# A change to a kernel

A Trainium2 kernel in raw Bass. Each change is traced through the code before it is run; then its result is given, and at the end why.

## The inputs

From the reference program:

~~~python
D_MODEL = 1024
BATCH = 1
SEQ = 1024
DEPTH = 1
DA_HEADS = 4
DA_HEAD_DIM = 64
DA_V_DIM = 2 * DA_HEAD_DIM
DA_QK_WIDTH = DA_HEADS * 2 * DA_HEAD_DIM
DA_WIDTH = DA_HEADS * DA_V_DIM
Q_BLOCK = 128
HB_HEADS = 4
HB_HEAD_DIM = 64
HB_WIDTH = HB_HEADS * HB_HEAD_DIM
MAX_NEG_LOGIT = 80.0
GC_HEADS = 4
GC_KEY_DIM = 32
GC_VAL_DIM = 64
GC_KEY_WIDTH = GC_HEADS * GC_KEY_DIM
GC_WIDTH = GC_HEADS * GC_VAL_DIM
GC_GATE_RANK = 16
GC_GATE_NORMALIZER = 16.0
CHUNK = 64
N_BRANCH = 3
D_FF = 4 * D_MODEL
N_MOD = 6
EPS = 1e-6
IN_SIZES = (DA_QK_WIDTH, DA_QK_WIDTH, DA_WIDTH,
            HB_WIDTH, HB_WIDTH, HB_WIDTH, HB_WIDTH, HB_WIDTH,
            GC_KEY_WIDTH, GC_KEY_WIDTH, GC_WIDTH, GC_WIDTH,
            GC_GATE_RANK, GC_GATE_RANK,
            N_BRANCH * D_MODEL)
D_IN = (2 * DA_QK_WIDTH + DA_WIDTH + 5 * HB_WIDTH + 2 * GC_KEY_WIDTH + 2 * GC_WIDTH
        + 2 * GC_GATE_RANK + N_BRANCH * D_MODEL)
DEPTH_2 = 2
HEAD_DIM = 64
ROPE_THETA = 500000.0
GRID_W = 64
def setup_inputs(seed=0):
    out = dict(first_inputs(seed))
    for name, value in second_inputs(seed + 1).items():
        if name != "x":
            out[name + "_2"] = value
    return out
def setup_inputs(seed=0):
    import zlib
    import numpy as np
    out = dict(_drawn_inputs(seed))
    spreads = {}
    factors = {'diff_subln_g': 4.325,
     'hgrn_norm_g': 4.165,
     'gla_gate_b': 4.848,
     'gla_norm_g': 4.706,
     'norm_mix_2': 2.85,
     'even_gmlp_norm_2': 4.384,
     'even_b_spatial_2': 4.292,
     'odd_cq_norm_2': 8.0,
     'odd_ckv_norm_2': 8.0,
     'odd_dq_norm_2': 8.0,
     'odd_dk_norm_2': 8.0,
     'final_norm_2': 2.837}
    for name, (base, spread) in spreads.items():
        noise = np.random.default_rng([zlib.crc32(name.encode()), seed]).standard_normal(out[name].shape)
        drawn = base * np.exp(spread * noise) if base else spread * noise
        out[name] = __import__('jax').numpy.asarray(drawn.astype(out[name].dtype))
    for name, factor in factors.items():
        out[name] = (out[name] * factor).astype(out[name].dtype)
    return out
~~~

## The kernel

This version passes the check below. Parts that the changes do not touch are left out, as marked.

~~~python
import concourse.bass as bass
from concourse import mybir
from concourse.alu_op_type import AluOpType as ALU
from contextlib import ExitStack
import numpy as np
F32 = mybir.dt.float32
F32R = mybir.dt.float32r
U32 = mybir.dt.uint32
U8 = mybir.dt.uint8
ACT = mybir.ActivationFunctionType
AX = mybir.AxisListType
P = 128
S = 1024
D = 1024
NT = S // P
KD = D // P
HALF = 512
# ... lines 18 to 21 left out
LOWEST = -3.0e38
class Stage:
    def __init__(self, nc, name):
        self.nc, self.name, self.ctx, self.sems = nc, name, ExitStack(), []
# ... lines 26 to 31 left out
    def sb(self, name, shape, dt=F32):
        return self.ctx.enter_context(self.nc.sbuf_tensor(f"{self.name}_{name}", shape, dt))
    def ps(self, name, shape):
        return self.ctx.enter_context(self.nc.psum_tensor(f"{self.name}_{name}", shape, F32))
    def sem(self, name):
        self.sems.append(self.nc.alloc_semaphore(f"{self.name}_{name}"))
        return self.sems[-1]
    def block(self):
        return self.ctx.enter_context(self.nc.Block())
class Steps:
    def __init__(self, eng, sem):
        self.eng, self.sem, self.n, self.base = eng, sem, 0, 0
    def __call__(self, ins):
        ins.then_inc(self.sem, 1)
        self.n += 1
        self.eng.wait_ge(self.sem, self.base + self.n)
    def turn(self, i, per):
        self.start, self.per, self.base = self.n, per, i * per
    def turned(self, turns):
        assert self.n - self.start == self.per, (self.n - self.start, self.per)
        self.n, self.base = self.start + self.per * turns, 0
# ... lines 53 to 64 left out
        first, self.used = self.used, self.used + count
# ... lines 66 to 92 left out
def twin_buffer(nc, ctx, name, shape):
    with nc.sbuf_tensor(f"{name}_r", shape, F32R) as reduced:
        pass
    return ctx.enter_context(nc.sbuf_tensor(name, shape, F32)), reduced
# ... lines 97 to 107 left out
        first = m["ring"].take(NCH)
# ... lines 109 to 111 left out
        bias, mod = st.sb("bias", [P, NCH, HALF]), st.sb("mod", [P, NCH, HALF])
# ... lines 113 to 115 left out
        out, TP = st.ps("out", [P, 2, HALF]), st.ps("tp", [P, 2, KD, P])
# ... lines 117 to 122 left out
        block = st.block()
        NORMED = {4: (0,), 5: (1, 2), 6: (3,), 7: (4, 5), 8: (6,), 9: (7,)}
        flat = mod[:, :, :].rearrange("p c n -> p (c n)")
        shift, scale = flat[:, 0:D], flat[:, D:2 * D]
# ... lines 127 to 129 left out
        def _(sp):
            for t in range(NT):
                sp.dma_start(x[:, t, :], m["x"][t * P:(t + 1) * P, :]).then_inc(x_in[t], 16)
            m["ring"].feed(sp)
        @block.gpsimd
        def _(pool):
            pool.dma_start(ccol[:], m["c_col"]).then_inc(loaded, 16)
            pool.dma_start(g[:], m["norm_mix_g"]).then_inc(loaded, 16)
            pool.dma_start(m["ident"][:], m["ident_dram"]).then_inc(m["ident_in"], 16)
            pool.memset(bias[:, :, :].rearrange("p c n -> p (c n)"), 0.0).then_inc(zeroed, 1)
            pool.wait_ge(zeroed, 1)
            pool.dma_start(bias[0:1, :, :].rearrange("p c n -> p (c n)"), m["ada_b"][0:1, :]).then_inc(bias_in, 16)
            for c in range(4, NCH, 2):
                pool.wait_ge(added, c + 2)
                pool.dma_start(m["mod"][0:1, c * HALF:(c + 2) * HALF], flat[0:1, c * HALF:(c + 2) * HALF])\
                    .then_inc(stored, 16)
            pool.wait_ge(stored, 16 * (NCH - 4) // 2)
# ... lines 147 to 220 left out
def norm_stage(nc, m, name, src, gain, out=None):
    with Stage(nc, name) as st:
        turned, K2 = out is None, KD // 2
        x, g, junk = st.sb("x", [P, NT, D]), st.sb("gain", [P, D]), st.sb("junk", [P, D])
        ss, rs = st.sb("ss", [P, NT]), st.sb("rs", [P, NT])
        TP = st.ps("tp", [P, 2, KD, P])
        gain_in, squared, mean_in, root, h_ready, turned_up, act_took, dve_took, stored, stepped = (
            st.sem(s) for s in ("gain_in", "squared", "mean_in", "root", "h_ready", "turned_up", "act_took", "dve_took",
                                "stored", "stepped"))
        x_in = [st.sem(f"x_in{t}") for t in range(NT)]
        block = st.block()
        @block.sync
        def _(sp):
            for t in range(NT):
                sp.dma_start(x[:, t, :], src[t * P:(t + 1) * P, :]).then_inc(x_in[t], 16)
                if t == 0:
                    sp.dma_start(g[:], gain).then_inc(gain_in, 16)
            m["ring"].feed(sp)
            if out is not None:
                for t in range(NT):
                    sp.wait_ge(h_ready, t + 1)
                    sp.dma_start(out[t * P:(t + 1) * P, :], x[:, t, :]).then_inc(stored, 16)
                sp.wait_ge(stored, 16 * NT)
# ... lines 244 to 273 left out
                    dve.tensor_copy(m["hT"][:, K2:KD, (t - 3) * P:(t - 2) * P], TP[:, (t - 3) % 2, K2:KD, :])\
# ... lines 275 to 277 left out
            def _(pe):
                for t in range(NT):
                    pe.wait_ge(h_ready, t + 1)
                    if t >= 2:
                        pe.wait_ge(act_took, t - 1)
                        pe.wait_ge(dve_took, t - 1)
                    for k in range(KD):
                        ins = pe.transpose(TP[:, t % 2, k, :], x[:, t, k * P:(k + 1) * P], m["ident"][:])
                    ins.then_inc(turned_up, 1)
# ... lines 287 to 305 left out
    def __init__(self, st, units, maps, scale, bias=None):
        self.units, self.maps, self.scale, self.bias = units, maps, scale, bias
        self.n_sc = 2 * maps
        self.S = st.ps("scores", [P, 4, HALF])
        self.TP = st.ps("turned", [P, NT, P])
        self.O = st.ps("outs", [P, 2, HALF])
        self.sc = st.sb("sc", [P, self.n_sc, S])
        self.pT = st.sb("pT", [P, 2, NT, P])
# ... lines 314 to 319 left out
            st.sem(x) for x in ("scored", "s_free", "shifted", "exped", "mixed", "turned_p", "tp_free",
                                "sc_free", "evacuated", "pv_done", "out_done"))
# ... lines 322 to 387 left out
    def dve(self, dve, i, step, out, bias=None, minus_lam=None):
# ... lines 389 to 427 left out
def turn_over(pe, psum, src, ident, done, free, tiles=range(KD)):
# ... lines 429 to 434 left out
def take_turned(act, psum, dst, done, free, tiles=range(KD)):
# ... lines 436 to 441 left out
        even = kind == "even"
        NS, WIDE, NB = (6, 3 * P, 2) if even else (2, 3 * P + 64, 3)
        N, SIZE, HEADS = NS * NT, KD * WIDE, 2 * NB
# ... lines 445 to 451 left out
        A, TP = st.ps("acc", [P, 4, HALF]), st.ps("tp", [P, 2, HALF])
        (par_in, h_split, w_split, done, x_in, x_ready, xt_done, y_in, root_in, root, stepped) = (
            st.sem(s_) for s_ in ("par_in", "h_split", "w_split", "done", "x_in", "x_ready", "xt_done", "y_in",
                                  "root_in", "root", "stepped"))
# ... lines 456 to 469 left out
        LOADS = 1 if even else 3
        block = st.block()
# ... lines 472 to 596 left out
        N = 2 * NT
        first = m["ring"].take(1)
# ... lines 599 to 601 left out
        low = buf[:, slots[3], 0:NT * LOW].rearrange("p (t c) -> p t c", c=LOW)
# ... lines 603 to 616 left out
        A, TP, CT = st.ps("acc", [P, 4, HALF]), st.ps("tp", [P, 2, HALF]), st.ps("ct", [P, 2, HALF])
# ... lines 618 to 635 left out
        block = st.block()
# ... lines 637 to 781 left out
                dve.tensor_tensor(h_low[:, :, toks], m["hT"][:, :, toks], h_high[:, :, toks].bitcast(F32), ALU.subtract)\
# ... lines 783 to 854 left out
def mla_gemm_stage(nc, m, slot):
    with Stage(nc, "mla_gemm") as st:
        G, W, WH, RO = 4, 96, 320, 32
        N = 2 * NT
# ... lines 859 to 865 left out
        A, TP = st.ps("acc", [P, 4, HALF]), st.ps("tp", [P, 2, 2 * G, P])
        par_in, done, x_in, x_ready, xt_done, y_in, stepped = (
            st.sem(s_) for s_ in ("par_in", "done", "x_in", "x_ready", "xt_done", "y_in", "stepped"))
        v_stored = [st.sem(f"v_stored{b}") for b in range(3)]
        y_stored = [st.sem(f"y_stored{b}") for b in range(2)]
        block = st.block()
        @block.sync
        def _(sp):
            sp.dma_start(cos[:], m["cos_mla"]).then_inc(par_in, 16)
            sp.dma_start(sin[:], m["sin_mla"]).then_inc(par_in, 16)
# ... lines 876 to 918 left out
        def _(act):
            for n in range(N + 1):
# ... lines 921 to 932 left out
                if n >= 1:
# ... lines 934 to 937 left out
                    act.activation(y[:, i % 2, :, :], TP[0:W, i % 2, :, :], ACT.Copy).then_inc(y_in, 1)
        @block.vector
        def _(dve):
            step = Steps(dve, stepped)
            dve.wait_ge(par_in, 32)
            for n in range(N):
# ... lines 944 to 946 left out
                c4, s4 = (u[:, t * 16:(t + 1) * 16].unsqueeze(1).to_broadcast([P, G, 16]) for u in (cos, sin))
                tm = [tmp[:, j, :].rearrange("p (h c) -> p h c", c=16) for j in range(4)]
                rope(step, dve, q[:, :, 64:80], q[:, :, 80:96], c4, s4, tm)
                step(dve.tensor_copy(k[:, :, 64:96], keep_rope[:, t, :].unsqueeze(1).to_broadcast([P, G, RO])))
# ... lines 951 to 958 stand in the diff
            qk, qk_low, qk_high = (t_.rearrange("p b (h a s) -> p b h a s", h=2, a=2)[0:96] for t_ in (
                m["ring"].buf[:, 0:2, :], m["ring"].buf_r[:, 0:2, :], m["ring"].buf_r[:, 2:4, :]))
        else:
            qk, qk_low = twin_buffer(nc, st.ctx, f"{kind}_qk", [P, 2, 2, S])
            qk_high = st.sb("qk_high", [P, 2, 2, S], F32R)
        VW = 64 if kind == "gqa" else P
# ... lines 965 to 971 stand in the diff
        SA = st.ps("scores", [P, 4, HALF])
        TP = st.ps("turned", [P, 2, 4, P])
        OR = st.ps("outs", [P, 2, HALF])
        (table_in, high, low, scored, shifted, exped, t_done, ev_act, ev_dve, inverse, wide, r_done, r_in, pv_done,
         normed) = (
            st.sem(x) for x in ("table_in", "high", "low", "scored", "shifted", "exped", "t_done", "ev_act", "ev_dve",
# ... lines 978 to 998 stand in the diff
                else:
                    for what, of in ((0, 16 + 3 * (p // 2) + p % 2), (1, 16 + 3 * (p // 2) + 2)):
                        sp.dma_start(qk[:, b, what, :], m["qkT"][of, :, :]).then_inc(qk_in[b], 16)
                if p >= 2:
                    sp.wait_ge(pv_done, NT * (p - 1))
                c = HALF + 64 * (p // 2) if kind == "gqa" else P * p
                sp.dma_start(v[:, b, :, :], m["v"][:, c:c + VW].rearrange("(t p) c -> p t c", p=P))\
                  .then_inc(v_in[b], 16)
                if p == 1 and not mla:
                    m["ring"].feed(sp)
        @block.tensor
        def _(pe):
            for n in range(-1, N + 1):
                if n + 1 < N:
                    p, qb = divmod(n + 1, NT)
                    b = p % 2
                    if qb == 0:
                        pe.wait_ge(low, p + 1)
                    if n >= 0:
                        pe.wait_ge(shifted, 2 * (n + 1))
                    toks = slice(qb * P, (qb + 1) * P)
                    if mla:
                        for hd in range(2):
                            for half in range(2):
                                cols = slice(half * HALF, (half + 1) * HALF)
# ... lines 1024 to 1027 left out
                    else:
                        qh, kh = qk_high[:, b, 0, toks], qk_high[:, b, 1, :]
                        ql, kl = qk_low[:, b, 0, toks], qk_low[:, b, 1, :]
                        passes = ((qh, kh), (qh, kl), (ql, kh))
                        for half in range(2):
                            cols = slice(half * HALF, (half + 1) * HALF)
# ... lines 1034 to 1040 left out
                def turn(hd):
                    u = 2 * n + hd
                    pe.wait_ge(exped, u + 1)
                    for half in range(2):
                        if u >= 1:
                            pe.wait_ge((ev_act, ev_dve)[half], u)
                        for k in range(4):
                            kb = 4 * half + k
                            ins = pe.transpose(TP[:, half, k, :], sc[:, u % 3, kb * P:(kb + 1) * P], m["ident"][:])
                        ins.then_inc(t_done, 1)
# ... lines 1051 to 1074 left out
        def _(act):
# ... lines 1076 to 1080 left out
            def exp(u):
                act.wait_ge(shifted, u + 1)
                act.activation(sc[:, u % 3, :], sc[:, u % 3, :], ACT.Exp, bias=nm[:, u % 4:u % 4 + 1], scale=-1.0,
                               accum_out=rs[:, u % 8:u % 8 + 1]).then_inc(exped, 1)
            for n in range(-1, N + 1):
                if n == -1 or (n % NT == 5 and n // NT + 1 < PAIRS):
# ... lines 1087 to 1090 left out
                    act.activation(qk_high[(slice(None), p % 2) + rest], qk[(slice(None), p % 2) + rest], ACT.Copy).then_inc(high, 1)
# ... lines 1092 to 1097 left out
                if 0 <= n < N:
# ... lines 1099 to 1102 left out
                    act.activation(rib[:, n % 2, :].rearrange("p (h c) -> p h c", h=2),
                                   ri[:, c:c + 2].unsqueeze(2).to_broadcast([P, 2, 64]), ACT.Copy).then_inc(wide, 1)
                if n + 1 < N:
                    exp(2 * n + 3)
                if n >= 1 and n % 2 == 0:
                    g = n // 2 - 1
                    act.wait_ge(pv_done, n)
                    if g >= 1:
                        act.wait_ge(normed, g)
# ... lines 1112 to 1131 stand in the diff
                if u >= 3:
                    dve.wait_ge(pv_done, (u - 3) // 2 + 1)
                dve.tensor_copy(pT[:, u % 3, 4:8, :], TP[:, 1, :, :]).then_inc(ev_dve, 1)
            for n in range(-1, N + 1):
                if n == -1 or (n % NT == 6 and n // NT + 1 < PAIRS):
                    p = n // NT + 1
                    dve.wait_ge(high, p + 1)
                    of = (slice(None), p % 2) + rest
                    dve.tensor_tensor(qk_low[of], qk[of], qk_high[of].bitcast(F32), ALU.subtract).then_inc(low, 1)
# ... lines 1141 to 1146 left out
                if 0 <= n < N:
                    dve.wait_ge(exped, 2 * n + 2)
                    c = 2 * (n % 4)
                    if n >= 4:
                        dve.wait_ge(wide, n - 3)
                    dve.reciprocal(ri[:, c:c + 2], rs[:, c:c + 2]).then_inc(inverse, 1)
                    take(2 * n + 1)
                if n >= 1 and n % 2 == 0:
                    g = n // 2 - 1
                    p, o = g // 4, (g % 4) * 2 * P
# ... lines 1157 to 1162 stand in the diff
        buf, buf_r = m["ring"].buf, m["ring"].buf_r
        w_high = st.sb("w_high", [P, 2, SLOT], F32R)
        o_high, o_low = st.sb("o_high", [P, KD, S], F32R), m["hT_r"]
        raw = st.sb("raw", [P, KEEP, 3, HALF])
        merged = m["oN"]
        tp = st.ps("tp", [P, 2, KD, P])
        U = st.ps("up", [P, 4, HALF])
        turned, o_cast, o_split, w_cast, w_split, u_done, u_free, sig_done, summed, stepped = (
            st.sem(x) for x in ("turned", "o_cast", "o_split", "w_cast", "w_split", "u_done", "u_free", "sig_done",
                                "summed", "stepped"))
        raw_in = [st.sem(f"raw_in{b}") for b in range(KEEP)]
        block = st.block()
        ROWS = (range(0, 4), range(4, 6), range(6, 8))
        HT, N = NT // 2, 2 * KD
# ... lines 1177 to 1182 left out
        def _(sp):
            for g in range(N):
                th, ct = unit(g)
                if g >= KEEP:
                    sp.wait_ge(summed, g - KEEP + 1)
                sp.dma_start(raw[:, g % KEEP, :, :], m["gates"].rearrange("(b c) p s -> p b c s", b=3)
                             [:, :, ct, th * HALF:(th + 1) * HALF]).then_inc(raw_in[g % KEEP], 16)
                if g == KEEP:
                    m["ring"].feed(sp)
        @block.tensor
        def _(pe):
            def turn(t):
                if t >= 2:
                    pe.wait_ge(o_split, t - 1)
                for k in range(KD):
                    ins = pe.transpose(tp[:, t % 2, k, :], m["oN"][:, t, k * P:(k + 1) * P], m["ident"][:])
                ins.then_inc(turned, 1)
# ... lines 1200 to 1225 left out
            def cast(ct):
                act.wait_ge(m["up_in"][ct // 4], 16)
                act.activation(chunk(w_high, ct), chunk(buf, ct), ACT.Copy).then_inc(w_cast, 1)
# ... lines 1229 to 1270 left out
def diff_gemm_stage(nc, m):
    with Stage(nc, "diff_gemm") as st:
        NS, N, KEEP = 5, 3 * NT, 3
        buf, buf_r = m["ring"].buf, m["ring"].buf_r
        h_high = buf_r[:, 2:4, :].rearrange("p a n -> p (a n)").rearrange("p (k s) -> p k s", k=KD)
        more, more_r = twin_buffer(nc, st.ctx, "diff_gemm_more", [P, 2, SLOT])
        raw = [t_[:, b, :] for t_ in (buf, more) for b in range(2)]
        low = [t_[:, b, :] for t_ in (buf_r, more_r) for b in range(2)]
# ... lines 1279 to 1281 left out
        A = st.ps("acc", [P, 4, HALF])
        w_cast, w_split, done, x_in = (st.sem(s_) for s_ in ("w_cast", "w_split", "done", "x_in"))
# ... lines 1284 to 1287 left out
        block = st.block()
# ... lines 1289 to 1297 left out
        def _(sp):
            src = m["w_diff"].rearrange("h p (k n) -> h p k n", k=KD)
            for s_ in range(1, NS):
                b = s_ % RING
                if s_ >= RING:
                    sp.wait_ge(done, LAST[s_ - RING])
                sp.dma_start(kn(of(raw, s_)), src[s_ - 1, :, :, 0:2 * P]).then_inc(w_in[b], 16)
        @block.gpsimd
        def _(pool):
            for n in range(N):
                pool.wait_ge(x_in, n + 1)
                if n < NT:
                    dst = m["v"][n * P:(n + 1) * P, 0:HALF]
                else:
                    what, half = divmod(n - NT, 2)
                    dst = m["qkT"][what, :, half * HALF:(half + 1) * HALF]
                pool.dma_start(dst, x[:, n % KEEP, :]).then_inc(stored[n % KEEP], 16)
            for b in range(KEEP):
                pool.wait_ge(stored[b], 16 * len(range(b, N, KEEP)))
# ... lines 1317 to 1357 left out
        def _(dve):
            def low_w(s_):
                dve.wait_ge(w_cast, s_ + 2)
                dve.tensor_tensor(of(low, s_), of(raw, s_), high(s_).bitcast(F32), ALU.subtract).then_inc(w_split, 1)
            for part in range(2):
                dve.wait_ge(w_cast, part + 1)
                dve.tensor_tensor(half_of(of(low, 0), part), half_of(of(raw, 0), part), half_of(high(0), part).bitcast(F32),
                                  ALU.subtract).then_inc(w_split, 1)
            for s_ in range(1, NS):
                low_w(s_)
def diff_stage(nc, m):
    with Stage(nc, "diff") as st:
        H, N = 4, 4 * NT
        qk, qk_low = twin_buffer(nc, st.ctx, "diff_qk", [P, 2, 2, S])
        qk_high = m["ring"].buf_r[:, 2, :].rearrange("p (b a s) -> p b a s", b=2, a=2)
        v = st.sb("v", [P, NT, HALF])
        sc = st.sb("sc", [P, 4, S])
        mixes = m["ring"].buf[:, 3, 0:2 * S].rearrange("p (b s) -> p b s", b=2)
        pT = st.sb("pT", [P, 2, NT, P])
        table = st.sb("table", [P, 2, 1920])
# ... lines 1378 to 1381 left out
        SA = st.ps("scores", [P, 4, HALF])
        TP = st.ps("turned", [P, 2, 4, P])
        O = st.ps("outs", [P, 2, HALF])
        (par_in, v_in, high, low, scored, shifted, exped, mixed, t_done, ev, pv_done, normed, root_in, root, stepped) = (
            st.sem(x) for x in ("par_in", "v_in", "high", "low", "scored", "shifted", "exped", "mixed", "t_done", "ev",
                                "pv_done", "normed", "root_in", "root", "stepped"))
        qk_in = [st.sem(f"qk_in{b}") for b in range(2)]
        table_in = [st.sem(f"table_in{b}") for b in range(2)]
        block = st.block()
# ... lines 1391 to 1455 left out
            def exp(u):
                act.wait_ge(shifted, u + 1)
                act.activation(sc[:, u % 4, :], sc[:, u % 4, :], ACT.Exp, bias=nm[:, u % 4:u % 4 + 1], scale=-1.0,
                               accum_out=rs[:, u % 8:u % 8 + 1]).then_inc(exped, 1)
# ... lines 1460 to 1528 left out
                    dve.tensor_scalar(m["oN"][:, w % NT, (w // NT) * P:(w // NT + 1) * P], O[:, w % 2, 0:P],
                                      ri[:, c:c + 1], None, ALU.mult).then_inc(normed, 1)
# ... lines 1531 to 1542 left out
def out_norm_stage(nc, m, name, src, gain, gate=None, scale=None, shift=None, turned=range(KD), keep=None, ahead=None, o_turned_in=None):
    with Stage(nc, name) as st:
        first = m["ring"].take(2)
# ... lines 1546 to 1553 left out
        sc, sh, gt = h[:, 1, :], st.sb("shift", [P, D]), st.sb("gate", [P, D])
        ss, rs = st.sb("ss", [P, NT]), st.sb("rs", [P, NT])
        TP, Y, TH = st.ps("tp", [P, 2, KD, P]), st.ps("y_ps", [P, 2, HALF]), st.ps("th", [P, KD, P])
# ... lines 1557 to 1566 left out
        block = st.block()
# ... lines 1568 to 1593 left out
        def _(pool):
            for t in range(NT):
                pool.wait_ge(added, 2 * t + 2)
                pool.dma_start(m["x1"][t * P:(t + 1) * P, :], x[:, t % KEEP, :]).then_inc(stored[t % KEEP], 16)
                if keep is not None:
                    pool.wait_ge(h_ready, t + 1)
                    pool.dma_start(keep[t * P:(t + 1) * P, :], h[:, t % 2, :]).then_inc(kept[t % 2], 16)
            for b in range(KEEP):
                pool.wait_ge(stored[b], 16 * len(range(b, NT, KEEP)))
            if keep is not None:
                for b in range(2):
                    pool.wait_ge(kept[b], 16 * NT // 2)
# ... lines 1606 to 1736 left out
def mlp_stage(nc, m):
    with Stage(nc, "mlp") as st:
# ... lines 1739 to 1754 left out
        Z, Y = st.ps("z", [P, 4, HALF]), st.ps("y_ps", [P, 4, HALF])
        TH = Z[:, :, :].rearrange("p (b a) n -> p b (a n)", b=2).rearrange("p b (k n) -> p b k n", n=P)
        x_in, h_split, w_split, z_done, z_free, r_free, u_in, y_done, y_free, stepped, added, stored = (
            st.sem(s) for s in ("x_in", "h_split", "w_split", "z_done", "z_free", "r_free", "u_in", "y_done",
# ... lines 1759 to 1770 stand in the diff
                sp.wait_ge(y_done, i * NY + NY)
                mlp_load(m, sp, 1, bass.ds(i * 2 + 3, 1))
            sp.wait_ge(z_done, TURNS * NZ)
            sp.dma_start(g_final, m["final_norm_g"]).then_inc(gains_in, 16)
            sp.dma_start(g_even, m["norm_mix_2_0"]).then_inc(gains_in, 16)
            m["ring"].feed(sp)
        @block.gpsimd
        def _(pool):
            for t in range(NT):
                pool.wait_ge(x1_ready, t + 1)
                pool.dma_start(m["x1"][t * P:(t + 1) * P, :], x[:, t, :]).then_inc(stored, 16)
            pool.wait_ge(stored, 16 * NT)
        @block.tensor
        def _(pe):
            pe.wait_ge(h_split, 1)
            def hidden(i):
                pe.wait_ge(w_split, i * 2 + 1)
                for n in range(NZ):
# ... lines 1789 to 1791 left out
                    for k in range(KD):
                        cols, toks = slice(f * P, (f + 1) * P), slice(th * HALF, (th + 1) * HALF)
# ... lines 1794 to 1797 left out
            def output(i, n, half, t):
                if n >= 4:
                    pe.wait_ge(y_free, i * NY + (n - 3))
                for k in range(F):
# ... lines 1802 to 1805 left out
                    toks, cols = slice(t * P, (t + 1) * P), slice(half * HALF, (half + 1) * HALF)
# ... lines 1807 to 1932 left out
        first = m["ring"].take(1)
# ... lines 1934 to 1939 left out
        par_in, z_done, z_free, root_in, root, v_ready, mixed, gated, stepped = (
            st.sem(s) for s in ("par_in", "z_done", "z_free", "root_in", "root", "v_ready", "mixed", "gated",
                                "stepped"))
        block = st.block()
        @block.sync
        def _(sp):
            for t, src in ((gn, m["even_gmlp_norm_2"]), (ws, m["w_spatial"]), (bs, m["b_spatial"])):
                sp.dma_start(t[:], src).then_inc(par_in, 16)
            m["ring"].feed(sp)
# ... lines 1949 to 1967 left out
        def _(act):
            for t in range(NT):
                act.wait_ge(z_done, t + 1)
                act.activation(z[:, t, :], Z[:, t % 4, :], ACT.Gelu_apprx_tanh).then_inc(z_free, 1)
            m["ring"].release(act)
            act.wait_ge(root_in, 1)
            act.activation(ss[:, :, :], ss[:, :, :], ACT.Sqrt).then_inc(root, 1)
# ... lines 1975 to 1990 left out
                dve.scalar_tensor_tensor(m["oN"][:, :, 768 + g * C:768 + (g + 1) * C],
                                         M[:, g % 2, :].rearrange("p (t c) -> p t c", c=C), bs[:, g:g + 1], u,
                                         ALU.add, ALU.mult).then_inc(gated, 1)
# ... lines 1994 to 2572 left out
def moe_stage(nc, m, layer):
    with Stage(nc, f"moe{layer}") as st:
# ... lines 2575 to 2615 left out
        def _(sp):
            sp.dma_start(wr[:].rearrange("p k n -> p (k n)"), (m["w_router_0"], m["w_router_1"])[layer]).then_inc(wr_in, 16)
            m["ring"].feed(sp)
# ... lines 2619 to 2720 left out
            def cast(i, n):
                m["ring"].wait(act, first + n, i, SLOTS)
                act.activation(w_high[n % RING], buf[:, (first + n) % RING, :], ACT.Copy).then_inc(w_cast, 1)
# ... lines 2724 to 2779 left out
        def _(dve):
# ... lines 2781 to 2847 left out
            def body(i, more):
                for j in range(EJ):
# ... lines 2850 to 2860 left out
                    if after:
                        low_x(i, j + 2, 1)
                        low(i, 3 * j + 6)
            per_turn(dve, TURNS, body)
def build_program(nc, m, out):
    with ExitStack() as ctx:
        m["mod"] = nc.dram_tensor("mod_rows", (1, 6 * D), F32, kind="Internal").ap()
        m["x1"] = nc.dram_tensor("x_rows", (S, D), F32, kind="Internal").ap()
        m["qkT"] = nc.dram_tensor("qk_turned", (22, P, S), F32, kind="Internal").ap()
# ... lines 2870 to 2875 stand in the diff
        m["oN"], m["oN_r"] = twin_buffer(nc, ctx, "oN", [P, NT, D])
        m["ident_dram"], m["ident"] = m["ident"], ctx.enter_context(nc.sbuf_tensor("identity", [P, P], F32))
        m["ident_in"] = ctx.enter_context(nc.semaphore("ident_in"))
        m["mlp_w_in"] = [ctx.enter_context(nc.semaphore(f"mlp_w_in{j}")) for j in range(2)]
        m["v_in"] = ctx.enter_context(nc.semaphore("v_in"))
        m["up_in"] = [ctx.enter_context(nc.semaphore(f"up_in{j}")) for j in range(2)]
# ... lines 2882 to 2888 left out
        merge_stage(nc, m)
        out_norm_stage(nc, m, "out", m["x"], m["norm_mlp_g"], gate=2, scale=4, shift=3, turned=(), ahead=mlp_ahead(m),
                       o_turned_in=m["oN"])
        m["ring"].limit = BEFORE_MLP + 1
        mlp_stage(nc, m)
# ... lines 2894 to 2900 stand in the diff
        mla_gemm_stage(nc, m, odd_gemm_stage(nc, m))
        heads_stage(nc, m, "mla")
        m["ring"].limit = m["ring"].total
        heads_stage(nc, m, "gqa")
        out_norm_stage(nc, m, "out_odd", m["x1"], m["norm_ffn_2_1"], turned=(), keep=m["h"])
# ... lines 2906 to 2912 left out
def weight_slots(a):
    slots = []
    def dense(w):
        for c in range(0, w.shape[1], HALF):
            part = w[:, c:c + HALF]
# ... lines 2918 to 3038 left out
~~~

## The check

Each version is built for the chip and then run in the instruction-level simulator with its race detector on. The run must end, and the outputs must be finite and agree with the reference within bounds. A version can fail by a data race, a semaphore race, a deadlock, NaN or inf, wrong values, a read of memory that it has not written, or a refusal by the build. The simulator fills memory that was never written with NaN and refuses most reads of bytes that still belong to an earlier tile. The race detector takes semaphore waits and drains, with what follows from them, as order. Queue order serves between TensorE's matmuls and transposes, except in the row-tile case below; on another engine it does not order a compute instruction's write after an earlier compute instruction's read, whatever the distance. It also counts as data races, when nothing orders them, two engines on one PSUM bank and 32-partition quadrant, reads included; two matmuls from different row tiles of one tiling mode into one bank and quadrant; and two Pool instructions in which different Q7 cores both read or both write the same 16 partitions, the cores being counted from each operand's start partition. A wait on an engine's compute instruction covers its earlier compute instructions. Most reads of SBUF or PSUM bytes last written under another tensor's name are refused, padding included.

## Change 1, to the kernel above

~~~diff
--- before.py
+++ after.py
@@ -951,8 +951,8 @@
                 dve.nop().then_inc(x_ready, 1)
 def heads_stage(nc, m, kind):
     with Stage(nc, kind) as st:
-        even, mla = kind == "even", kind == "mla"
-        PAIRS, K0 = {"even": (6, 0), "mla": (4, 0), "gqa": (4, 4)}[kind]
+        mla = kind == "mla"
+        PAIRS, K0 = {"mla": (4, 0), "gqa": (4, 4)}[kind]
         N = PAIRS * NT
         scale = 96.0 ** -0.5 if mla else 0.125
         if mla:
@@ -965,7 +965,7 @@
         v = st.sb("v", [P, 2, NT, VW])
         sc = st.sb("sc", [P, 3, S])
         pT = st.sb("pT", [P, 3, NT, P])
-        table = st.sb("table", [P, 1920 if even else S])
+        table = st.sb("table", [P, S])
         nm, rs, ri, rib = st.sb("nm", [P, 4]), st.sb("rs", [P, 8]), st.sb("ri", [P, 8]), st.sb("rib", [P, 2, P])
         rsb = st.sb("rsb", [P, 2 * P])
         wait_taker = st.sb("wait_taker", [P, 4])
@@ -978,21 +978,16 @@
                                 "inverse", "wide", "r_done", "r_in", "pv_done", "normed"))
         qk_in = [st.sem(f"qk_in{b}") for b in range(2)]
         v_in = [st.sem(f"v_in{b}") for b in range(2)]
-        LOADS = 1 if even else 2
+        LOADS = 2
         rest = (slice(None),) * (3 if mla else 2)
         block = st.block()
         @block.sync
         def _(sp):
-            if even:
-                sp.dma_start(table[:], m["dilated"]).then_inc(table_in, 16)
             for p in range(PAIRS):
                 b = p % 2
                 if p >= 2:
                     sp.wait_ge(scored, 2 * NT * (p - 1))
-                if even:
-                    sp.dma_start(qk[:, b, :, :], m["qkT"][2 * p:2 * p + 2, :, :].rearrange("a p n -> p a n"))\
-                      .then_inc(qk_in[b], 16)
-                elif mla:
+                if mla:
                     for a in range(2):
                         sp.dma_start(qk[:, b, :, a, :], m["qkT"][8 * a + 2 * p:8 * a + 2 * p + 2, 0:96, :]
                                      .rearrange("h p n -> p h n")).then_inc(qk_in[b], 16)
@@ -1112,20 +1107,16 @@
                     act.activation(rsb[:], OR[:, g % 2, 2 * P:4 * P], ACT.Copy).then_inc(r_in, 1)
         @block.vector
         def _(dve):
-            if even:
-                dve.wait_ge(table_in, 16)
-            else:
-                dve.memset(table[:], 0.0).then_inc(table_in, 1)
-                dve.wait_ge(table_in, 1)
+            dve.memset(table[:], 0.0).then_inc(table_in, 1)
+            dve.wait_ge(table_in, 1)
             def shift(u):
                 dve.wait_ge(scored, u + 1)
                 if u >= 3:
                     dve.wait_ge(t_done, 2 * (u - 3) + 2)
-                c = 896 - P * (u // 2 % NT) if even else 0
                 dve.memset(wait_taker[:, u % 4:u % 4 + 1], 0.0)
                 dve.tensor_tensor_reduce(out=sc[:, u % 3, :],
                                          in0=SA[:, 2 * (u % 2):2 * (u % 2) + 2, :].rearrange("p a n -> p (a n)"),
-                                         in1=table[:, c:c + S], scale=-scale, scalar=-LOWEST, op0=ALU.add, op1=ALU.min,
+                                         in1=table[:, :], scale=-scale, scalar=-LOWEST, op0=ALU.add, op1=ALU.min,
                                          accum_out=nm[:, u % 4:u % 4 + 1]).then_inc(shifted, 1)
             def take(u):
                 dve.wait_ge(t_done, 2 * u + 2)
@@ -1157,6 +1148,295 @@
                     dve.wait_ge(r_in, g + 1)
                     dve.tensor_tensor(m["hT"][:, K0 + p, o:o + 2 * P], OR[:, g % 2, 0:2 * P], rsb[:], ALU.mult)\
                        .then_inc(normed, 1)
+def band_rows(m, sp, done):
+    sp.dma_start(m["band_row"][0:1, 32:512], m["dilated"][0:1, 0:1920].rearrange("o (y s) -> o y s", s=4)[:, :, 0],
+                 allow_slow_non_contiguous=True)\
+      .then_inc(done, 16)
+    sp.dma_start(m["band_row"][0:1, 1:32], m["dilated"][P - 1:P, 0:124].rearrange("o (y s) -> o y s", s=4)[:, :, 3],
+                 allow_slow_non_contiguous=True)\
+      .then_inc(done, 16)
+    sp.dma_start(m["band_row"][0:1, 544:1024], m["alibi"][0, 0:1, 0:1920].rearrange("o (y s) -> o y s", s=4)[:, :, 0],
+                 allow_slow_non_contiguous=True)\
+      .then_inc(done, 16)
+    sp.dma_start(m["band_row"][0:1, 513:544], m["alibi"][0, P - 1:P, 0:124].rearrange("o (y s) -> o y s", s=4)[:, :, 3],
+                 allow_slow_non_contiguous=True)\
+      .then_inc(done, 16)
+    for y in (0, HALF):
+        sp.dma_start(m["band_row"][0:1, y:y + 1], m["dilated"][0:1, 0:1]).then_inc(done, 16)
+    sp.wait_ge(done, 96)
+    sp.dma_start(m["band"][:, :], m["band_row"][0:1, :].to_broadcast([P, 1024])).then_inc(done, 16)
+    sp.wait_ge(done, 112)
+def even_heads_stage(nc, m):
+    with Stage(nc, "even") as st:
+        PAIRS, DIL, NEAR = 6, 4, 256
+        N = PAIRS * NT
+        scale = 0.125
+        qk, qk_low = twin_buffer(nc, st.ctx, "even_qk", [P, 2, 2, S])
+        qk_high = st.sb("qk_high", [P, 2, 2, S], F32R)
+        v = st.sb("v", [P, 2, 19, P])
+        sc = st.sb("sc", [P, 4, HALF])
+        pT = st.sb("pT", [P, 4, 4, P])
+        tables, dist = st.sb("tables", [P, 2, 384]), st.sb("dist", [P, 2, 384])
+        near, far = st.sb("near", [P, 2, 2, 2, NT]), st.sb("far", [P, 2, 2, 2, 2, NT])
+        e, den, c = st.sb("e", [P, 2, 2, NT]), st.sb("den", [P, 2, NT]), st.sb("c", [P, 2, 2, 2, NT])
+        o = m["oN"][:, :, 0:HALF].rearrange("p (a b j) x -> p a b j x", a=2, b=2)
+        wide = st.sb("wide", [P, 2, 2, 2, 64])
+        parts = st.sb("parts", [P, 2, 2, P])
+        wait_taker = st.sb("wait_taker", [P, 4])
+        SA = st.ps("scores", [P, 3, HALF])
+        TP = st.ps("turned", [P, 2, 4, P])
+        OR = st.ps("outs", [P, 2, HALF])
+        CT = st.ps("factors", [P, 2, 2, P])
+        (table_in, high, low, scored, shifted, exped, t_act, t_dve, ev_act, ev_dve, pv_done, o_in, perm_done, d_in, e_in,
+         c_ready, c_turned, c_used, merged, widened, stepped) = (
+            st.sem(x) for x in ("table_in", "high", "low", "scored", "shifted", "exped", "t_act", "t_dve", "ev_act",
+                                "ev_dve", "pv_done", "o_in", "perm_done", "d_in", "e_in", "c_ready", "c_turned", "c_used",
+                                "merged", "widened", "stepped"))
+        qk_in = [st.sem(f"qk_in{b}") for b in range(2)]
+        v_in = [st.sem(f"v_in{b}") for b in range(2)]
+        block = st.block()
+        def of_residue(ap):
+            return ap.rearrange("p (j i r) -> p j r i", r=DIL, i=P)
+        def queries(ap, part, t):
+            return of_residue(ap)[:, t // DIL, t % DIL, :] if part else ap[:, t * P:(t + 1) * P]
+        def keys(ap, part, t):
+            if part:
+                return ap.rearrange("p (k r) -> p r k", r=DIL)[:, t % DIL, :]
+            first = min(max(t * P - P // 2, 0), S - NEAR)
+            return ap[:, first:first + NEAR]
+        def v_tile(part, t, kb):
+            if part:
+                return 11 + 2 * (t % DIL) + kb
+            return {0: 7 + kb, NT - 1: 9 + kb}.get(t, t - 1 + kb)
+        def table_of(part, t):
+            shift = (P if t < DIL else 0) if part else {0: P, NT - 1: 0}.get(t, P // 2)
+            return tables[:, part, shift:shift + NEAR]
+        def merge_blocks(n):
+            p, l = n // NT - 1, n % NT
+            return [(p, l - 3)] if 0 <= p < PAIRS and 3 <= l < 7 else []
+        def merging(n, l):
+            return 1 <= n // NT <= PAIRS and n % NT == l
+        @block.sync
+        def _(sp):
+            band = m["band"].rearrange("i x -> (i x)")[P - 1:P - 1 + 1023 * P].rearrange("(i x) -> i x", x=1023)
+            middle = slice(768, 1152)
+            sp.dma_start(tables[:, 0, :], m["dilated"][:, middle]).then_inc(table_in, 16)
+            sp.dma_start(dist[:, 0, :], m["alibi"][0, :, middle]).then_inc(table_in, 16)
+            sp.dma_start(tables[:, 1, :], band[:, 0:384]).then_inc(table_in, 16)
+            sp.dma_start(dist[:, 1, :], band[:, HALF:HALF + 384]).then_inc(table_in, 16)
+            for p in range(PAIRS):
+                b = p % 2
+                if p >= 2:
+                    sp.wait_ge(scored, 2 * NT * (p - 1))
+                sp.dma_start(qk[:, b, :, :], m["qkT"][2 * p:2 * p + 2, :, :].rearrange("a p n -> p a n"))\
+                  .then_inc(qk_in[b], 16)
+                if p >= 2:
+                    sp.wait_ge(pv_done, NT * (p - 1))
+                rows = m["v"][:, P * p:P * p + P]
+                for to, src in ((slice(0, 7), rows[P // 2:S - P // 2, :]), (slice(7, 9), rows[0:NEAR, :]),
+                                (slice(9, 11), rows[S - NEAR:S, :])):
+                    sp.dma_start(v[:, b, to, :], src.rearrange("(t p) c -> p t c", p=P)).then_inc(v_in[b], 16)
+                for r in range(DIL):
+                    sp.dma_start(v[:, b, 11 + 2 * r:13 + 2 * r, :],
+                                 rows.rearrange("(k p r) c -> r p k c", r=DIL, p=P)[r]).then_inc(v_in[b], 16)
+                if p == 1:
+                    m["ring"].feed(sp)
+        @block.tensor
+        def _(pe):
+            def scores(n):
+                p, t = divmod(n, NT)
+                b = p % 2
+                if t == 0:
+                    pe.wait_ge(low, p + 1)
+                if n >= 2:
+                    pe.wait_ge(shifted, 2 * n - 1)
+                (qh, ql), (kh, kl) = ([(x[:, b, a, :]) for x in (qk_high, qk_low)] for a in range(2))
+                for part in range(2):
+                    for j, (q_, k_) in enumerate(((qh, kh), (qh, kl), (ql, kh))):
+                        for hd in range(2):
+                            r = slice(64 * hd, 64 * hd + 64)
+                            ins = pe.matmul(SA[:, (2 * n + hd) % 3, part * NEAR:(part + 1) * NEAR],
+                                            queries(q_[r, :], part, t), keys(k_[r, :], part, t), start=j == 0, stop=j == 2)
+                            if part == 1 and j == 2:
+                                ins.then_inc(scored, 1)
+            def turn(n, hd):
+                u = 2 * n + hd
+                pe.wait_ge(exped, u + 1)
+                if n >= 1:
+                    pe.wait_ge((ev_act, ev_dve)[hd], n)
+                for k in range(4):
+                    ins = pe.transpose(TP[:, hd, k, :], sc[:, u % 4, k * P:(k + 1) * P], m["ident"][:])
+                ins.then_inc((t_act, t_dve)[hd], 1)
+            def values(w):
+                p, t = divmod(w, NT)
+                b = p % 2
+                if t == 0:
+                    pe.wait_ge(v_in[b], 7 * 16 * (p // 2 + 1))
+                if w >= 2:
+                    pe.wait_ge(o_in, w - 1)
+                pe.wait_ge(ev_act, w + 1)
+                pe.wait_ge(ev_dve, w + 1)
+                for part in range(2):
+                    for kb in range(2):
+                        for hd in range(2):
+                            ins = pe.matmul(OR[64 * hd:64 * hd + 64, w % 2, part * P:(part + 1) * P],
+                                            v[:, b, v_tile(part, t, kb), 64 * hd:64 * hd + 64],
+                                            pT[:, (2 * w + hd) % 4, 2 * part + kb, :], start=kb == 0, stop=kb == 1)
+                ins.then_inc(pv_done, 1)
+            def permute(p):
+                pe.wait_ge(exped, 2 * NT * (p + 1))
+                if p:
+                    pe.wait_ge(c_used, 4 * p)
+                stats = near[:, p % 2, :, :, :].rearrange("p s h (j b) -> p b (s h) j", b=DIL)
+                for r in range(DIL):
+                    for b in range(DIL):
+                        ins = pe.matmul(CT[32 * b:32 * b + 32, 0, 0, 8 * r:8 * r + 8].rearrange("p (x j) -> p x j", j=2),
+                                        m["ident"][:, r:P:DIL], stats[:, b, :, :], start=True, stop=True)
+                ins.then_inc(perm_done, 1)
+            def turn_c(p, g):
+                i = 4 * p + g
+                pe.wait_ge(widened, i + 1)
+                if g:
+                    pe.wait_ge(c_used, i)
+                for a in range(2):
+                    for part in range(2):
+                        ins = pe.transpose(CT[:, a, part, :], wide[:, a, part, :, :], m["ident"][:])
+                ins.then_inc(c_turned, 1)
+            for n in range(-1, N + NT):
+                if n + 1 < N:
+                    scores(n + 1)
+                if 0 <= n < N:
+                    turn(n, 0)
+                if 1 <= n <= N:
+                    values(n - 1)
+                if 0 <= n < N:
+                    turn(n, 1)
+                if merging(n, 0):
+                    permute(n // NT - 1)
+                for p, g in merge_blocks(n):
+                    turn_c(p, g)
+        @block.scalar
+        def _(act):
+            def cast(p):
+                act.wait_ge(qk_in[p % 2], 16 * (p // 2 + 1))
+                if p >= 2:
+                    act.wait_ge(scored, 2 * NT * (p - 1))
+                act.activation(qk_high[:, p % 2, :, :], qk[:, p % 2, :, :], ACT.Copy).then_inc(high, 1)
+            def exp(u):
+                n, hd = divmod(u, 2)
+                p, t = divmod(n, NT)
+                act.wait_ge(shifted, u + 1)
+                if p >= 2 and t == 0:
+                    act.wait_ge(c_ready, p - 1)
+                for part, stats in enumerate((near[:, p % 2], far[:, p % 2, 1])):
+                    x = sc[:, u % 4, part * NEAR:(part + 1) * NEAR]
+                    ins = act.activation(x, x, ACT.Exp, bias=stats[:, 0, hd, t:t + 1], scale=-1.0,
+                                         accum_out=stats[:, 1, hd, t:t + 1])
+                ins.then_inc(exped, 1)
+            for n in range(-1, N + NT):
+                if n == -1 or (n % NT == 5 and n // NT + 1 < PAIRS):
+                    cast(n // NT + 1)
+                if 0 <= n < N:
+                    act.wait_ge(t_act, n + 1)
+                    if n >= 2:
+                        act.wait_ge(pv_done, n - 1)
+                    act.activation(pT[:, 2 * n % 4, :, :], TP[:, 0, :, :], ACT.Copy).then_inc(ev_act, 1)
+                if n + 1 < N:
+                    exp(2 * n + 2)
+                    exp(2 * n + 3)
+                if 1 <= n <= N:
+                    w = n - 1
+                    p, t = divmod(w, NT)
+                    act.wait_ge(pv_done, w + 1)
+                    if p >= 2 and t == 0:
+                        act.wait_ge(merged, 4 * (p - 1))
+                    act.activation(o[:, p % 2, :, t // DIL, (t % DIL) * P:(t % DIL + 1) * P],
+                                   OR[:, w % 2, 0:NEAR].rearrange("p (a n) -> p a n", a=2), ACT.Copy).then_inc(o_in, 1)
+                if merging(n, 1):
+                    act.wait_ge(d_in, n // NT)
+                    act.activation(e[:, :, :, :], e[:, :, :, :], ACT.Exp).then_inc(e_in, 1)
+                for p, g in merge_blocks(n):
+                    i = 4 * p + g
+                    act.wait_ge(c_ready, p + 1)
+                    if i:
+                        act.wait_ge(c_turned, i)
+                    for a in range(2):
+                        q = 2 * g + a
+                        ins = act.activation(wide[:, a, :, :, :], c[:, p % 2, :, :, q:q + 1].to_broadcast([P, 2, 2, 64]), ACT.Copy)
+                    ins.then_inc(widened, 1)
+        @block.vector
+        def _(dve):
+            step = Steps(dve, stepped)
+            dve.wait_ge(table_in, 64)
+            def shift(u):
+                n, hd = divmod(u, 2)
+                p, t = divmod(n, NT)
+                dve.wait_ge(scored, u + 1)
+                if n >= 2:
+                    dve.wait_ge((t_act, t_dve)[hd], n - 1)
+                dve.memset(wait_taker[:, u % 4:u % 4 + 1], 0.0)
+                for part, stats in enumerate((near[:, p % 2], far[:, p % 2, 1])):
+                    cols = slice(part * NEAR, (part + 1) * NEAR)
+                    ins = dve.tensor_tensor_reduce(out=sc[:, u % 4, cols], in0=SA[:, u % 3, cols],
+                                                   in1=table_of(part, t), scale=-scale, scalar=-LOWEST, op0=ALU.add,
+                                                   op1=ALU.min, accum_out=stats[:, 0, hd, t:t + 1])
+                ins.then_inc(shifted, 1)
+            def factors(p):
+                dve.wait_ge(perm_done, p + 1)
+                f = far[:, p % 2]
+                step(dve.tensor_copy(f[:, 0].rearrange("p s h (j r) -> p r (s h) j", r=DIL),
+                                     CT[:, 0, 0, 0:32].rearrange("p (r x j) -> p r x j", r=DIL, j=2)))
+                step(dve.tensor_tensor(den[:, :, :], f[:, 0, 0], f[:, 1, 0], ALU.min))
+                if p:
+                    dve.wait_ge(c_ready, p)
+                dve.tensor_tensor(e[:, :, :, :], den[:, :, :].unsqueeze(1).to_broadcast([P, 2, 2, NT]), f[:, :, 0], ALU.subtract)\
+                   .then_inc(d_in, 1)
+            def weights(p):
+                f = far[:, p % 2]
+                dve.wait_ge(e_in, p + 1)
+                step(dve.tensor_tensor(f[:, :, 1], e[:, :, :, :], f[:, :, 1], ALU.mult))
+                step(dve.tensor_tensor(den[:, :, :], f[:, 0, 1], f[:, 1, 1], ALU.add))
+                step(dve.reciprocal(den[:, :, :], den[:, :, :]))
+                dve.tensor_tensor(c[:, p % 2, :, :, :], e[:, :, :, :], den[:, :, :].unsqueeze(1).to_broadcast([P, 2, 2, NT]),
+                                  ALU.mult).then_inc(c_ready, 1)
+            def merge(p, g):
+                i = 4 * p + g
+                dve.wait_ge(c_turned, i + 1)
+                dve.wait_ge(o_in, NT * (p + 1))
+                if i:
+                    dve.wait_ge(merged, i)
+                for a in range(2):
+                    j, r = divmod(2 * g + a, DIL)
+                    dve.tensor_tensor(parts[:, a, 0, :], o[:, p % 2, 0, j, r:HALF:DIL], CT[:, a, 0, :], ALU.mult)
+                    ins = dve.tensor_tensor(parts[:, a, 1, :], o[:, p % 2, 1, j, r * P:(r + 1) * P], CT[:, a, 1, :], ALU.mult)
+                ins.then_inc(c_used, 1)
+                dve.wait_ge(c_used, i + 1)
+                out = of_residue(m["hT"][:, p, :])[:, g // 2, 2 * (g % 2):2 * (g % 2) + 2, :]
+                dve.tensor_tensor(out, parts[:, :, 0, :], parts[:, :, 1, :], ALU.add).then_inc(merged, 1)
+            step(dve.tensor_scalar(dist[:, :, :], dist[:, :, :], -128.0, 1.0e30, ALU.is_ge, ALU.mult))
+            step(dve.tensor_scalar(dist[:, 0, :], dist[:, 0, :], -1.0e30, None, ALU.add))
+            dve.tensor_tensor(tables[:, 0, :], tables[:, 0, :], dist[:, 0, :], ALU.add)
+            step(dve.tensor_tensor(tables[:, 1, :], tables[:, 1, :], dist[:, 1, :], ALU.subtract))
+            for n in range(-1, N + NT):
+                if n == -1 or (n % NT == 6 and n // NT + 1 < PAIRS):
+                    p = n // NT + 1
+                    dve.wait_ge(high, p + 1)
+                    dve.tensor_tensor(qk_low[:, p % 2, :, :], qk[:, p % 2, :, :], qk_high[:, p % 2, :, :].bitcast(F32),
+                                      ALU.subtract).then_inc(low, 1)
+                if n + 1 < N:
+                    shift(2 * n + 2)
+                    shift(2 * n + 3)
+                if 0 <= n < N:
+                    dve.wait_ge(t_dve, n + 1)
+                    if n >= 2:
+                        dve.wait_ge(pv_done, n - 1)
+                    dve.tensor_copy(pT[:, (2 * n + 1) % 4, :, :], TP[:, 1, :, :]).then_inc(ev_dve, 1)
+                if merging(n, 1):
+                    factors(n // NT - 1)
+                if merging(n, 2):
+                    weights(n // NT - 1)
+                for p, g in merge_blocks(n):
+                    merge(p, g)
 def merge_stage(nc, m):
     with Stage(nc, "merge") as st:
         KEEP = 2
@@ -1759,12 +2039,14 @@
                                 "y_free", "stepped", "added", "stored"))
         gains_in, squared, mean_in, root, x1_ready, h_ready, h_turned, h_taken = (
             st.sem(s) for s in ("gains_in", "squared", "mean_in", "root", "x1_ready", "h_ready", "h_turned", "h_taken"))
+        banded = st.sem("banded")
         block = st.block()
         NZ, NY = 2 * F, 2 * NT
         @block.sync
         def _(sp):
             sp.dma_start(x[:], m["x1"].rearrange("(t p) d -> p t d", p=P)).then_inc(x_in, 16)
             sp.dma_start(gt[:], m["mod"][0:1, 5 * D:6 * D].to_broadcast([P, D])).then_inc(x_in, 16)
+            band_rows(m, sp, banded)
             with sp.Fori(0, TURNS - 1) as i:
                 sp.wait_ge(z_done, i * NZ + NZ)
                 mlp_load(m, sp, 0, bass.ds(i * 2 + 2, 1))
@@ -2870,6 +3152,8 @@
         m["v"] = nc.dram_tensor("v_rows", (S, 768), F32, kind="Internal").ap()
         m["gs"] = nc.dram_tensor("gate_rows", (S, HALF), F32, kind="Internal").ap()
         m["gates"] = nc.dram_tensor("branch_gates", (3 * KD, P, S), F32, kind="Internal").ap()
+        m["band_row"] = nc.dram_tensor("band_row", (1, 1024), F32, kind="Internal").ap()
+        m["band"] = nc.dram_tensor("band_rows", (P, 1024), F32, kind="Internal").ap()
         m["h"] = nc.dram_tensor("h_rows", (S, D), F32, kind="Internal").ap()
         m["ring"] = Ring(nc, ctx, m["w_all"])
         m["hT"], m["hT_r"] = twin_buffer(nc, ctx, "hT", [P, KD, S])
@@ -2894,7 +3178,7 @@
         spatial_stage(nc, m)
         gemm_stage(nc, m, "even")
         m["ring"].limit = BEFORE_MLP + 1 + 2 + 48 + 1
-        heads_stage(nc, m, "even")
+        even_heads_stage(nc, m)
         out_norm_stage(nc, m, "out_even", m["x1"], m["norm_ffn_2_0"], turned=range(6, 8), keep=m["h"])
         moe_stage(nc, m, 0)
         norm_stage(nc, m, "norm_odd", m["x1"], m["norm_mix_2_1"])
~~~

### Trace

1. Hunks in order.
 - `heads_stage` loses its "even" case: `PAIRS`, `table` width, `LOADS`, the `m["dilated"]` load, the even qk load, the table offset `c`.
 - `band_rows` is new: seven DMAs into DRAM `band_row` (1×1024) and `band` (128×1024), semaphore to 112.
 - `even_heads_stage` is new: 8 PSUM banks (SA 3, TP 2, OR 2, CT 1), 20 compute semaphores, tables, a near part, a residue part, and a merge of the two.
 - `mlp_stage` gains semaphore `banded` and the call `band_rows`.
 - `build_program` gains two DRAM tensors and calls the new stage.

2. `heads_stage` for mla and gqa: does removal drop a needed wait? The memset with `then_inc(table_in, 1)` and its wait remain, `LOADS` is 2, and `table[:, :]` equals the former `table[:, 0:S]`. Unchanged for those two kinds.

3. `band_rows`: is every column written? 32:512 takes 480 values (1920/4), 1:32 takes 31 (124/4), 544:1024 takes 480, 513:544 takes 31, and columns 0 and 512 get fillers. Six DMAs give 96, which is waited before the broadcast; 112 is waited after it. The skill page on DMA requires the completion wait before a dependent DMA, and both are there. The even stage runs later than mlp. No unwritten byte.

4. PSUM rotation. `scores(n)` waits `shifted >= 2n-1`, so units up to 2n-2 are read. Slots 2n%3 and (2n+1)%3 last held 2n-3 and 2n-2. At n=2: slots 1 and 2, units 1 and 2, wait 3. Heads use row tiles 0 and 64 but different banks in one pass. In a bank, part 0 closes (`stop=j == 2`) before part 1's `start`, so clearing the bank's bits hurts nothing. TP bank hd waits `ev_* >= n`; OR bank w%2 waits `o_in >= w-1`, and its two interleaved heads sit in separate quadrants, which the skill page on PSUM calls independent.

5. CT is one bank. `permute(p)` waits `c_used >= 4p`. DVE reads it after `perm_done`. `turn_c(p,0)` waits `widened`, which follows `c_ready`, which follows the stepped copy. Later `turn_c` wait `c_used >= i`. PE and DVE never overlap there.

6. SBUF reuse. `sc` slot u%4: shift waits `t_act` or `t_dve` at n-1, so unit u-4 is transposed. `pT` waits `pv_done >= n-1`. `near` and `far` of parity p%2: exp waits `c_ready >= p-1`, and DVE has itself waited `perm_done` and `e_in` of pair p-2. `o` waits `merged >= 4(p-1)`; `merge` waits `o_in >= 8(p+1)`. `parts` waits `merged >= i`. `v` waits 7·16·(p//2+1), matching 3+4 DMAs. The unstepped addition to `tables[:, 0, :]` is covered by the wait on the following `step`.

7. Can the four streams lock? At n=9: PE emits scores(10), turn(9,0), values(8), turn(9,1). ACT needs `t_act >= 10`, then exp 20 and 21, then `o_in`. DVE does shifts 20 and 21 after scores(10), then takes turn(9,1), then `factors(0)` after the permute issued at n=8. ACT's `d_in >= 1` at n=9 follows. Weights come at n=10, widening and `turn_c` at 11 to 14. The last pair uses n=N to N+6, inside the range. No cycle.

8. Near geometry. The old code used `c = 896 - P * (u // 2 % NT)`, so row i, column y of `dilated` stands for key − query = y − 896 − i. The slice 768:1152 with shift 64 gives −64 + x − i, and the keys start at 128t−64: equal. For t=0 shift 128 and first key 0 agree; for t=7 shift 0 and first key 768 agree. Slots t−1, 7+kb and 9+kb hold those same rows.

9. Permutation. Residue query i of group j is token 512j+4i+r, in natural tile 4j+i//32, row 4(i%32)+r. `ident[:, r:P:DIL]` to partitions 32b with `stats` at t=4j+b places it at partition i. `merge` reads `r:HALF:DIL` for near and `r*P` for far. Consistent. `e` = exp(min − nm) is at most 1.

10. Residue table: which distance does `tables[:, 1, :]` hold? Column k≥32 of `band_row` is `dilated[0, 4(k-32)]`, distance 4(k−32)−896 = 4k−1024. Column 1 is `dilated[127, 3]`: 3−896−127 = −1020, also 4k−1024. Distance zero is column 256.

11. The view `[P - 1:P - 1 + 1023 * P]` with rows of 1023 puts (i, x) at flat 127+1023i+x = 1024i + (127−i+x), hence column 127−i+x. For t<4 the shift is 128, so key k reads column 255−i+k, distance 4(k−i)−4. The needed value is 4(k−i). For t≥4, shift 0, query index 128+i: column 127−i+k gives 4(k−i−129) against 4(k−128−i). Both are four tokens low.

12. Is the offset cancelled elsewhere? `dist[:, 1, :]` uses the same view at HALF and shifts alike. `keys` gives plain residue order k=0..255 and `v_tile` the same order, while `queries` gives i=0..127. Nothing compensates. At t≥4, i=127, k=0 even the filler column 0 is read, whereas true distance −1020 is column 1, the first one carefully filled.

13. Effect. `NEAR` with its 64-token margin implies that the −128 threshold stands for |d| ≤ 64; the alibi contents are not printed. Then true distance −64, kept by the near part, is read as −68 and counted again in the far part. True distance 68 is read as 64 and masked in both parts. All other far keys take the bias of a distance four lower. Values stay finite: every query still has far keys. Nearly every row of all six pairs is affected, with a whole key doubled or dropped among a few hundred.

14. Weighing: waits, banks and written bytes closed in steps 3 to 7, and nothing there stops the run. The certain fault is the one-column skew of the residue table, present on every schedule. The forecast is finite but wrong outputs; the remaining doubt is whether the bounds would absorb it.

Verdict before the run: it gives wrong values (chance of passing: 7 in 100).

### Result

The version failed with a data race.

~~~text
PsumBankConflict: PSUM bank conflict (core 0): PE WRITE(even_scores) and the earlier PE WRITE(even_scores) both use PSUM bank 0, partitions 0-31, and nothing orders them: the earlier instruction is PE instruction #9695 and engine PE is only synchronized with PE instructions through #9684. PSUM collision: two Tensor Engine matmuls from different row tiles (stationary operands at SBUF partitions 0 and 64, tiling mode 64x128) write the same PSUM bank quadrant (partitions 0-127 and 0-127) without ordering. The PE array runs different row tiles of one tiling mode concurrently; on trn2 this is NRT error 1004 (PSUM_COLLISION) at 4 or more fp32 columns per matmul and silently wrong sums at 1-2 columns.
Prior Instruction I-13960 :  PE Matmult out=[dt.float32@even_scores_set+256:[[1536, 128], [1, 256]]] in=[dt.float32r@even_qk_high_set+1024:[[4096, 64], [4, 256]], dt.float32r@even_qk_r_set:[[4096, 64], [4, 128]]] start_tensor_calc=False stop_tensor_calc=True tile_size=(64, 128) tile_position=(0, 0)  update:S[even_scored]++1
Current Instruction I-13963 :  PE Matmult out=[dt.float32@even_scores_set:[[1536, 128], [1, 256]]] in=[dt.float32r@even_qk_high_set+263232:[[4096, 64], [1, 256]], dt.float32r@even_qk_high_set+262272:[[4096, 64], [1, 128]]] start_tensor_calc=True stop_tensor_calc=False tile_size=(64, 128) tile_position=(64, 0) 
~~~

## Trying a fix

The message names unit 0, head 0, part 1, last pass (PE #9695, I-13960, row tile 0) and unit 3, head 1, part 0, first pass (I-13963, row tile 64), both in bank 0. `(2 * n + hd) % 3` gives slot 0 to units 0 and 3. PE issues `scores(1)` straight after `scores(0)`, and `if n >= 2` leaves it without a wait, so unit 0 may also be unread. The wait must start at n = 1, where `2 * n - 1` is already the right count: unit 0's shift follows its scored matmul. A fourth bank would exceed eight. No other first-use guard has this slip. Steps 10 to 12 also hold: the view starting at `P - 1` reads column 127-i+x, four tokens low; starting at `P` gives 128-i+x.

~~~diff
--- before.py
+++ after.py
@@ -1219,5 +1219,5 @@
         @block.sync
         def _(sp):
-            band = m["band"].rearrange("i x -> (i x)")[P - 1:P - 1 + 1023 * P].rearrange("(i x) -> i x", x=1023)
+            band = m["band"].rearrange("i x -> (i x)")[P:P + 1023 * P].rearrange("(i x) -> i x", x=1023)
             middle = slice(768, 1152)
             sp.dma_start(tables[:, 0, :], m["dilated"][:, middle]).then_inc(table_in, 16)
@@ -1249,5 +1249,5 @@
                 if t == 0:
                     pe.wait_ge(low, p + 1)
-                if n >= 2:
+                if n >= 1:
                     pe.wait_ge(shifted, 2 * n - 1)
                 (qh, ql), (kh, kl) = ([(x[:, b, a, :]) for x in (qk_high, qk_low)] for a in range(2))
~~~

At n = 1 the wait is for one shift, which needs only `scores(0)`, so no cycle arises; later turns keep their counts. It orders both the two row tiles and DVE's read before unit 3. The shifted view ends at 128 + 1023·128 = 131072, exactly the size of `band`, and distance zero falls on column 256. What remains is a later race in the merge, or a threshold that rests on the unprinted alibi values. Chance of passing: 79 in 100.

The patched version passed the check.

The run confirms that the patched version passes; it was not run on a chip. The wait orders unit 3 after DVE's read of unit 0, which cures the fault. It gives up the overlap of `scores(1)` with `shift(0)`, for unit 2 as well, whose slot was free. Starting the view at `P` agrees with the column arithmetic, but no run tested that hunk alone, so no run shows whether the check needed it.

## Why change 1 failed

The old `heads_stage` waited `shifted >= 2 * (n + 1)` before the score matmuls of block `n + 1` from its second trip on, and its four slots kept a head's row tile in the same banks.

A chip could be harmed. The PSUM page of the Trainium skill gives error 1004 for such row tiles at 4 or more columns, and these write 256. Unit 3 could also overwrite or collide with unit 0's scores while DVE had yet to read them.

The trace in hindsight. Step 4 went wrong. It wrote "`scores(n)` waits `shifted >= 2n-1`" as if for every n, then began the hand run "At n=2". The printed `if n >= 2:` excludes n=1, where its own formula gives previous holders −1 and 0. Its remark "different banks in one pass" left the next call unchecked. Step 14's claim that banks had closed falls with it.

The skew of steps 10 to 12 recounts correctly, and the patched version starts the view at `P`. Whether the skew alone would exceed the bounds, as step 14 forecast, was not run. Forecasting wrong values as the way of failing was wrong, since the race occurs on the second `scores` call.

To carry over. When units rotate through PSUM slots, run the first trip that reuses a slot and check that its wait is not skipped by the warm-up condition. Matmuls from different row tiles of one tiling mode into one bank and quadrant need an order besides queue order, even though both are on TensorE, and a reader on another engine must have finished before its slot is rewritten.
